# A change to a kernel

A Trainium2 kernel in Tile. Each change is traced through the code before it is run; then its result is given, and at the end why.

## The inputs

From the reference program:

~~~python
D_MODEL = 1024
BATCH = 1
SEQ = 256
DEPTH = 1
GRID_W = 64
CTX_LEN = 256
W_CONV = 1024
CONV_K = 31
W_LRU = 1024
LRU_HEADS = 8
LRU_HEAD_DIM = W_LRU // LRU_HEADS
LRU_CONV_K = 4
LRU_C = 8.0
N_GROUPS = 4
EXPERTS_PER_GROUP = 4
N_EXPERTS = N_GROUPS * EXPERTS_PER_GROUP
TOP_K_IN_GROUP = 2
D_EXPERT = 512
EPS = 1e-6
SPLITS = (W_CONV, 2 * W_CONV, 2 * W_CONV + W_LRU, 2 * W_CONV + 2 * W_LRU, 2 * W_CONV + 2 * W_LRU + D_MODEL)
REC0 = 2 * W_CONV + W_LRU
REC1 = 2 * W_CONV + 2 * W_LRU
IN_COLS = 2 * W_CONV + 2 * W_LRU + 2 * D_MODEL
kernel_name = "hybrid_conformer_rglru_hmoe_prefix_block"
~~~

The reference program's inputs, by name, type and shape:

~~~text
x: float32 [1, 256, 1024]
c: float32 [1, 1024]
ctx: float32 [1, 256, 1024]
c_ctx: float32 [1024]
w_ada: float32 [1, 1024, 6144]
b_ada: float32 [1, 6144]
g_mix: float32 [1, 1024]
w_in: float32 [1, 1024, 6144]
b_in: float32 [1, 6144]
conv_w: float32 [1, 31, 1024]
conv_b: float32 [1, 1024]
ln_g: float32 [1, 1024]
ln_b: float32 [1, 1024]
w_pa: float32 [1, 1024, 1024]
lru_conv_w: float32 [1, 4, 1024]
lru_conv_b: float32 [1, 1024]
w_r_f: float32 [1, 8, 128, 128]
b_r_f: float32 [1, 8, 128]
w_i_f: float32 [1, 8, 128, 128]
b_i_f: float32 [1, 8, 128]
lam_f: float32 [1, 1024]
w_r_b: float32 [1, 8, 128, 128]
b_r_b: float32 [1, 8, 128]
w_i_b: float32 [1, 8, 128, 128]
b_i_b: float32 [1, 8, 128]
lam_b: float32 [1, 1024]
w_pb: float32 [1, 1024, 1024]
w_o: float32 [1, 1024, 1024]
g_ffn: float32 [1, 1024]
w_grp: float32 [1, 1024, 4]
b_grp: float32 [1, 4]
w_er: float32 [1, 1024, 16]
b_er: float32 [1, 16]
w_gate: float32 [1, 16, 1024, 512]
w_up: float32 [1, 16, 1024, 512]
w_down: float32 [1, 16, 512, 1024]
g_final: float32 [1024]
~~~

## The kernel

This version passes the check below. Parts that the changes do not touch are left out, as marked.

~~~python
from contextlib import ExitStack
import concourse.bass as bass
import concourse.tile as tile
from concourse import mybir
from concourse._compat import with_exitstack
F32 = mybir.dt.float32
F32R = mybir.dt.float32r
BF = mybir.dt.bfloat16
I32 = mybir.dt.int32
AF = mybir.ActivationFunctionType
ALU = mybir.AluOpType
AX = mybir.AxisListType
PSUM = bass.MemoryType.PSUM
D = 1024
N = 256
NEXP = 16
FE = 512
EPS = 1e-6
XR0 = 3072
CAP = 64
STATIC = (8, 9, 10, 11)
NB = 15
NT = 8
NS = 2
WARM = (3, 3, 13, 3)
NR = 3
ROW = 96
# ... lines 28 to 31 left out
PLAN = "0:p0 0:w 0:k0 2:a 3:Z 3:b0 3:b1 3:m0 3:m1 4:A00 4:B00 4:F0 5:W0 5:k1 6:k2 8:V 8:m3 8:F1 9:F2 9:g0 9:m2 10:A01 11:W3 13:K0 13:k3 13:F3 14:W1 15:A02 15:X0 15:B01 16:C0 17:K1 17:K2 17:A03 18:K3 19:B02 21:A04 22:p1 23:A05 23:R000 23:U 23:G 24:B03 24:B04 25:R001 25:A06 26:W2 26:R010 28:F6 29:R011 29:F4 29:A07 30:Q00 30:F5 30:E01 30:K4 31:E00 32:F7 32:Q01 32:B05 32:X1 33:K5 34:C1 34:I000 35:K6 35:B06 35:g1 36:K7 37:S000 37:I010 37:A08 38:I001 39:I011 39:N00 40:N01 40:S001 41:S011 42:R100 43:R101 43:B07 43:D0 44:B08 44:A09 44:R110 45:N02 45:R111 45:N03 46:E11 47:N10 47:A10 48:N11 50:S010 50:B09 51:E10 51:A11 51:N12 51:A12 52:B10 53:N13 55:B11 55:Q10 56:I101 56:I100 57:A13 60:T10 61:B12 61:S101 63:Q11 63:S100 64:A14 64:B13 64:I111 65:A15 66:S111 66:I110 67:T11 69:B14 70:S110 71:B15 76:D1 79:T00"
VECS = (("g_mix", 1), ("b_shift", 1), ("b_scale", 1), ("b_half", 5), ("bxr", 1), ("conv_b", 1), ("ln_g", 1), ("ln_b", 1),
        ("lcw", 4), ("lcb", 1), ("lam_f", 1), ("lam_b", 1), ("brf", 1), ("bif", 1), ("brb", 1), ("bib", 1))
VI = {name: sum(n for _, n in VECS[:i]) for i, (name, _) in enumerate(VECS)}
NVEC = sum(n for _, n in VECS)
RANKS = (2, 4, 0, 6, 8)
# ... lines 38 to 40 left out
def hybrid_block(ctx: ExitStack, tc: tile.TileContext, a, out):
    nc = tc.nc
    in_order = [True]
    def io(ins):
        if in_order[0] is True or in_order[0] == ins.ins.engine:
            tc.keep_in_program_order(ins)
        return ins
    V, P, S, T = nc.vector, nc.gpsimd, nc.scalar, nc.tensor
    dma, dma2, dma3 = nc.sync.dma_start, nc.scalar.dma_start, nc.gpsimd.dma_start
    def keep_order(engines, since=0):
        for e in engines:
            before = None
            for ins in nc.cur_bb.bb.instructions[since:]:
                if ins.engine == e.engine:
                    if before is not None:
                        tc.add_manual_dep(ins, before, mybir.DependencyInfo(mybir.DependencyClass.NoSync,
                                                                            mybir.DependencyReason.DATA),
                                          reason="program order")
                    before = ins.name
    def pool(stack, name, side="left", **kw):
        return stack.enter_context(tc.tile_pool(name=name, bufs=1, side=side, **kw))
    cp = pool(ctx, "const")
    bp = pool(ctx, "big")
    wp = pool(ctx, "weights")
    front = ctx.enter_context(ExitStack())
    fp = pool(front, "front")
    ps = ctx.enter_context(tc.tile_pool(name="ps", bufs=1, space=PSUM))
    def big(shape, dt, name):
        return bp.tile(list(shape), dt, name=name, tag="b8", bufs=NB)
    def half(shape, dt=F32, name="t1"):
        return cp.tile(list(shape), dt, name=name, tag="t1", bufs=NS)
    def tmp(shape, dt=F32, name="t2"):
        return cp.tile(list(shape), dt, name=name, tag="t2", bufs=NT)
    def bank(tag, bufs, shape=(128, 512), dt=F32):
        return ps.tile(list(shape), dt, name=tag, tag=tag, bufs=bufs)
    def accum(i):
        return bank(("acca", "accb")[i % 2], 2)
    def misc(shape=(128, 512), dt=F32):
        return bank("misc", 2, shape, dt)
    def side_bank(shape=(128, 512)):
        return bank("side", 2, shape)
    def raw_tile(shape):
        return wp.tile(list(shape), F32, name="raw", tag="raw", bufs=NR)
    def bcast_rows(ap, n):
        return bass.AP(tensor=ap.tensor, offset=ap.offset, ap=[[0, 128], [1, n]])
    def after(ins, event):
        tc.add_manual_dep(ins.ins, event.ins.name,
                          mybir.DependencyInfo(mybir.DependencyClass.NoSync, mybir.DependencyReason.DATA),
                          reason="prefetch order")
    cc = fp.tile([128, 8, 2], F32, name="cc")
    io(dma(cc, a["cond"]))
    vecs = fp.tile([128, 8, NVEC], F32, name="vecs")
    io(dma2(vecs, a["vecs"]))
    xin = big([128, 2, D], F32, "xin")
    xv = a["x"][0].rearrange("(b p) d -> p b d", p=128)
    io(dma(xin, xv))
    jp = tmp([128, 128], I32, name="jp")
    io(P.iota(jp, pattern=[[1, 128]], base=0, channel_multiplier=-1))
    slots0 = cp.tile([128, 129], F32, name="slots0")
    io(P.iota(slots0, pattern=[[1, 129]], base=0, channel_multiplier=0,
           allow_small_or_imprecise_dtypes=True))
    slots = slots0[:, 1:129]
    ident = cp.tile([128, 128], F32, name="ident")
    io(V.tensor_scalar(ident, jp, 0.0, None, op0=ALU.is_equal))
    utri = cp.tile([128, 128], BF, name="utri")
    io(V.tensor_scalar(utri, jp, 0.0, None, op0=ALU.is_gt))
    onesb = cp.tile([128, 128], BF, name="onesb")
    io(V.memset(onesb, 1.0))
    tri4 = cp.tile([128, 4, 4], F32, name="tri4")
    io(V.tensor_tensor(tri4, slots0[:, 0:4, None].to_broadcast([128, 4, 4]),
                       slots0[:, None, 0:4].to_broadcast([128, 4, 4]), op=ALU.is_gt))
    inv = fp.tile([128, 128], F32, name="inv")
    io(V.memset(inv, 1.0 / D))
    bsel = fp.tile([38, 6], F32R, name="bsel")
    io(V.tensor_scalar(bsel, jp[0:38, 0:6], 0.0, None, op0=ALU.is_equal))
    io(V.tensor_scalar(bsel[32:38, :], jp[32:38, 32:38], 0.0, None, op0=ALU.is_equal))
    rsel = fp.tile([128, 4], F32, name="rsel")
    idh = ident.rearrange("p (h i r) -> p h i r", h=2, i=2)
    io(V.tensor_tensor(rsel.rearrange("p (i r) -> p i r", i=2), idh[:, 0, :, 0:2], idh[:, 1, :, 0:2], op=ALU.add))
    th = fp.tile([128, 8, 2], F32, name="th")
    io(S.activation(th, cc, AF.Tanh, scale=0.5))
    sc = fp.tile([128, 8, 32], F32, name="sc")
    io(V.memset(sc, 0.0))
    io(V.scalar_tensor_tensor(th, th, 1.0, cc, op0=ALU.add, op1=ALU.mult))
# ... lines 125 to 127 left out
    def ada_load(n):
        g, k = n // 8 + 1, n % 8
        ada_w[n] = raw_tile([128, 2048])
        dma(ada_w[n], a["w_rows"][g - 1, :, k])
    def ada_step(n):
        g, k = n // 8, n % 8
        if k == 0:
            ada_sum[g] = misc()
        for j in range(4):
            T.matmul(ada_sum[g][32 * j:32 * j + 32, :], sc[:, k], ada_w[n][:, 512 * j:512 * j + 512],
                     start=(k == 0), stop=(k == 7))
    def ada_store(g):
        arow = tmp([128, 512], name="arow")
        S.activation(arow, ada_sum[g], AF.Copy)
        dma(adas[g], arow.rearrange("(j r) c -> j r c", r=32)[:, 0, :])
    wsc, wraw = {}, {}
    def wload(src):
        raw = raw_tile((128, 4, 512))
        io(dma(raw, src))
        return raw
    for s4, c0 in enumerate((1024, 0, 1024, 0)):
        for i in range(2):
            wsc[s4, i] = big([128, 8, 256], F32, "wsc")
            io(dma(wsc[s4, i], a["w_mod"][s4, i]))
        wraw[c0, s4 // 2] = wload(a["w_in"][c0 // 512, s4 // 2])
    MAGIC = 0x5F3759DF
    def rsqrt(m, shape, alloc, e=V):
        y = alloc(shape, "rsy")
        t = alloc(shape, "rst")
        h = alloc(shape, "rsh")
        io(e.tensor_scalar(y.bitcast(I32), m.bitcast(I32), 1, None, op0=ALU.logical_shift_right))
        io(e.tensor_scalar(y.bitcast(I32), y.bitcast(I32), -1, MAGIC, op0=ALU.mult, op1=ALU.add))
        io(e.tensor_scalar(h, m, -0.5, None, op0=ALU.mult))
        n = shape[1]
        for _ in range(3):
            if n == 2:
                for b in range(n):
                    bs = slice(b, b + 1)
                    io(e.scalar_tensor_tensor(t[:, bs], y[:, bs], h[:, bs], y[:, bs], op0=ALU.mult, op1=ALU.mult))
                for b in range(n):
                    bs = slice(b, b + 1)
                    io(e.scalar_tensor_tensor(y[:, bs], t[:, bs], 1.5, y[:, bs], op0=ALU.add, op1=ALU.mult))
            else:
                io(e.tensor_tensor(t, y, y, op=ALU.mult))
                io(e.tensor_tensor(t, t, h, op=ALU.mult))
                io(e.scalar_tensor_tensor(y, t, 1.5, y, op0=ALU.add, op1=ALU.mult))
        return y
    def row_rstd(ssq, name):
        m = cp.tile([128, 2], F32, name=name)
        io(V.tensor_scalar(m, ssq, EPS, None, op0=ALU.add))
        return rsqrt(m, [128, 2], lambda s, n: cp.tile(s, F32, name=name + n))
    xnT = [big([128, 4, 512], F32, f"xnT{i}") for i in range(2)]
    def norm_scaled(si, src):
        xn = big([128, 2, D], F32, "xn")
        ssq = cp.tile([128, 2], F32, name=f"ssq{si}")
        for b in range(2):
            io(S.activation(xn[:, b], src[:, b], AF.Square, scale=1.0 / 32.0, accum_out=ssq[:, b:b + 1]))
        rs = row_rstd(ssq, f"rm{si}")
        for b in range(2):
            io(S.activation(xn[:, b], src[:, b], AF.Copy, scale=rs[:, b:b + 1]))
        return xn
    def norm_turned(si, xn, bs=(0, 1)):
        for b in bs:
            for h in range(2):
                pt = bank("side" if si == 0 and b else "misc", 2, (128, 4, 128))
                for q in range(4):
                    t = 4 * h + q
                    io(T.transpose(pt[:, q, :], xn[:, b, 128 * t:128 * t + 128], ident))
                c0 = 256 * si + 128 * b
                io(V.tensor_copy(xnT[h][:, :, c0:c0 + 128], pt))
# ... lines 198 to 202 left out
    mod = fp.tile([128, 2, 2, 8], F32, name="mod")
    gsc = fp.tile([128, 2, 8], F32, name="gsc")
    def modulate(rr, c0, ts):
        hxs = {}
        for t in ts:
            hxs[t] = tmp([128, 256], name="hxt")
            io(V.tensor_scalar(hxs[t], xnT[t // 4][:, t % 4, c0:c0 + 256], gsc[:, rr, t:t + 1], mod[:, 0, rr, t:t + 1],
                               op0=ALU.mult, op1=ALU.add))
            io(S.activation(hxh[t // 4][:, t % 4, c0:c0 + 256], hxs[t], AF.Copy))
        for t in ts:
            hi, lo = (x[t // 4][:, t % 4, c0:c0 + 256] for x in (hxh, hxl))
            io(V.tensor_tensor(lo, hxs[t], hi.bitcast(F32), op=ALU.subtract))
    def modulation_sums(s4):
        pm = misc((128, 256))
        for i in range(2):
            for k in range(8):
                r = 64 * (k % 2) + 32 * i
                io(T.matmul(pm[r:r + 32, :], sc[:, k], wsc[s4, i][:, k], start=(k < 2), stop=(k > 5)))
        arow = tmp([128, 256], name="arow")
        io(S.copy(arow, pm))
        return arow
    def modulation(s4, arow):
        pa = side_bank((128, 2, 2, 2))
        ts = slice(2 * s4, 2 * s4 + 2)
        for q in range(2):
            io(T.matmul(pa[:, q].rearrange("p i r -> p (i r)"), arow[:, 128 * q:128 * q + 128], rsel,
                        start=True, stop=True))
        io(V.tensor_tensor(mod[:, :, :, ts], pa.rearrange("p q i r -> p i r q"),
                        vecs[:, ts, VI["b_shift"]:VI["b_shift"] + 2].rearrange("p q i -> p i q")[:, :, None].to_broadcast([128, 2, 2, 2]), op=ALU.add))
        io(V.scalar_tensor_tensor(gsc[:, :, ts], mod[:, 1, :, ts], 1.0,
                               vecs[:, None, ts, VI["g_mix"]].to_broadcast([128, 2, 2]), op0=ALU.add, op1=ALU.mult))
        modulate(0, 256, (2 * s4, 2 * s4 + 1))
    def wsplit_half(raw, q):
        w = wp.tile([128, 2, 2, 512], F32R, name="ws", tag="ws", bufs=4)
        src = raw[:, 2 * q:2 * q + 2]
        S.activation(w[:, 0], src, AF.Copy)
        io(V.tensor_tensor(w[:, 1], src, w[:, 0].bitcast(F32), op=ALU.subtract))
        return [(w[:, 0, k], w[:, 1, k]) for k in range(2)]
    def wsplit(raw):
        return wsplit_half(raw, 0) + wsplit_half(raw, 1)
    def mms(ops, start, stop, w=1, paired=False):
        m = len(ops) // 2
        n = [(i, pr) for i in range(len(ops)) for pr in ((0, 0), (0, 1) if w == 0 else (1, 0))] + \
            [(i, (1, 0) if w == 0 else (0, 1)) for i in range(len(ops))]
        first = {i: n.index((i, (0, 0))) for i in range(m)}
        for j, (i, pr) in enumerate(n):
            o, l, r = ops[i]
            ins = io(T.matmul(o, l[pr[0]], r[pr[1]], start=start and first.get(i) == j and not (paired and i % 2),
                              stop=stop and j >= len(n) - m and not (paired and i % 2 == 0)))
        return ins
    last = [None]
    def add_bias(o, bhl, i, stop=False):
        io(T.matmul(o, bsel[:, i:i + 1].to_broadcast([38, 128]), bhl, start=True, stop=stop))
# ... lines 256 to 273 left out
    def tile_of(o, t):
        return o[t // 2][:, 256 * (t % 2):256 * (t % 2) + 256]
    def cut(w, t):
        return [x[:, 128 * t:128 * t + 128] for x in w]
    def hx(kk):
        return [x[kk // 4][:, kk % 4, 256:512] for x in (hxh, hxl)]
    def to_cm(src, alt=False):
        pt = bank("side" if alt else "misc", 2, (128, 4, 128))
        for q in range(4):
            io(T.transpose(pt[:, q, :], src[:, 128 * q:128 * q + 128], ident))
        return pt
    zd = tc.dram_tile([2, 4, 32, 4, 4 * ROW], F32, name="zd")
    z4s, csw, cps = {}, {}, {}
    def conv_fetch(t):
        z4s[t] = big([128, 4 * 4 * ROW], F32, "z4")
        src = zd[t // 4, t % 4].rearrange("c i x -> c (i x)")
        n = 4 * 4 * ROW - 4
        dma3(z4s[t][:, 0:n], bass.AP(tensor=src.tensor, offset=src.offset, ap=[[4 * 4 * ROW, 32], [1, 4], [1, n]]))
    def conv_weights(u):
        csw[u] = big([128, 2, 4, 8, 32], F32, "csw")
        dma(csw[u], a["conv_s"][:, 2 * u:2 * u + 2])
    def conv(t):
        if t % 2 == 0:
            cps[t // 2] = side_bank((128, 2, 256))
        o = cps[t // 2][:, t % 2]
        z = z4s[t].rearrange("p (i r w) -> p i r w", i=4, r=4)
        for m in range(8):
            for i in range(4):
                T.matmul(o[32 * i:32 * i + 32], csw[t // 2][:, t % 2, i, m], z[:, i, :, 4 * m:4 * m + 64],
                         start=(m == 0), stop=(m == 7))
        S.activation(yc[:, t], o, AF.Identity, bias=vec("conv_b", t))
    og = {}
    hb = fp.tile([128, 8, 5], F32, name="hb")
    def glu_tanh(h):
        ths, us = ([tmp([128, 2, 256], name=n) for _ in range(2)] for n in ("th", "us"))
        for t in range(4):
            io(S.activation(ths[t // 2][:, t % 2], tile_of(og[1024 + 512 * h], t), AF.Tanh, scale=0.5,
                            bias=hb[:, 4 * h + t, 1:2]))
        return ths, us
    def glu_half(ts, h):
        for t in range(4):
            io(S.activation(ts[1][t // 2][:, t % 2], tile_of(og[512 * h], t), AF.Identity, scale=0.5,
                            bias=hb[:, 4 * h + t, 0:1]))
    zs = []
    def pads(h):
        zs.append(big([128, 4, 4, ROW], F32, f"zpad{h}"))
        P.memset(zs[h][:, :, :, 0:15], 0.0)
        P.memset(zs[h][:, :, :, 79:ROW], 0.0)
    def glu(h, ts):
        z = zs[h]
        for p in range(2):
            th, us = (x[p].rearrange("p q (r w) -> p q r w", r=4) for x in ts)
            V.scalar_tensor_tensor(z[:, 2 * p:2 * p + 2, :, 15:79], th, 1.0, us, op0=ALU.add, op1=ALU.mult)
        for i in range(4):
            dma3(zd[h, :, :, i].rearrange("t c x -> c t x"), z[32 * i:32 * i + 32].rearrange("c t r w -> c t (r w)"))
    def glu_split(c0, h):
        for q in range(2):
            wglu[c0, 2 * h + q] = wsplit_half(wraw[c0, h], q)
    def glu_product(c0, s4):
        mms([(tile_of(og[c0], t), cut(wglu[c0, s4][k], t), hx(2 * s4 + k)) for k in range(2) for t in range(4)],
            start=(s4 == 0), stop=(s4 == 3), w=0, paired=True)
# ... lines 335 to 337 left out
    def fetch(n):
        if n < 2 * len(cols):
            h, c0 = n % 2, cols[n // 2]
            wraws[n] = wload(a["w_in"][c0 // 512, h])
    def cast(n, q):
        if n < 2 * len(cols):
            wparts[n, q] = wsplit_half(wraws[n], q)
    def product(n, q):
        h, c0 = n % 2, cols[n // 2]
        both = XR0 <= c0 < XR0 + D
        if h + q == 0:
            outs[c0] = [accum(t) for t in range(4 if both else 2)]
        o, w = outs[c0], wparts[n, q]
        ks = [4 * h + 2 * q + k for k in range(2)]
        last[0] = mms([(o[t] if both else tile_of(o, t), cut(w[k % 2], t),
                        (hxh[k // 4][:, k % 4], hxl[k // 4][:, k % 4]) if both else hx(k)) for k in ks for t in range(4)],
                      start=(h + q == 0), stop=(h + q == 2), w=0, paired=not both)
    warm = bank("accb", 2)
    for _ in range(WARM0):
# ... lines 357 to 378 left out
    ct = big([128, 2, D], F32, "ct")
    dma(ct, a["ctx"][0].rearrange("(b p) d -> p b d", p=128))
    fetch(1)
    modulation(3, pms)
    def vec(name, t, off=0):
        i = VI[name] + off
        return vecs[:, t, i:i + 1]
    def c16(name):
        return fp.tile([128, 8, 2], F32, name=name)
# ... lines 388 to 393 left out
        V.scalar_tensor_tensor(ab, mx, 2.0, lam, op0=ALU.mult, op1=ALU.add)
        yield
        V.tensor_scalar(ab, ab, 87.0, None, op0=ALU.min)
# ... lines 397 to 422 left out
        V.tensor_tensor(ee, ee, sx, op=ALU.mult)
        yield
        V.tensor_scalar(zz, ee, 2.0, None, op0=ALU.add)
# ... lines 426 to 428 left out
        V.tensor_tensor(zz, zz, ee, op=ALU.mult)
        yield
        V.tensor_tensor(z2, zz, zz, op=ALU.mult)
# ... lines 432 to 439 left out
        V.tensor_tensor(pol, pol, zz, op=ALU.mult)
        yield
        V.scalar_tensor_tensor(pol, pol, 2.0, mx, op0=ALU.mult, op1=ALU.add)
# ... lines 443 to 445 left out
        V.tensor_scalar(p4, pol, 4.0, None, op0=ALU.mult)
# ... lines 447 to 457 left out
    def some_constants():
        for _ in range(23):
            next(consts, None)
    def router_weights():
        dma(wr, a["w_route"])
        dma(br20, bcast_rows(a["b_route"], 20))
    cns = []
    wex = (a["w_gate"][0], a["w_up"][0], a["w_down"][0])
    PAT = "b" * (sum(L0) + sum(L1)) + "r" * NR + "wwww" + "b" * L2
    groups = [("s", 0, 4)] + [("d", r, 4 if r == 8 else 2) for r in RANKS]
    chunks = []
    for g, (_, _, ne) in enumerate(groups):
# ... lines 470 to 474 left out
    nxt = [0, 0]
    eps = []
    def chunk_tile(m):
        nxt[1] += 1
        kind = PAT[(nxt[1] - 1) % len(PAT)]
        if kind == "b":
            return big([128, m, 2048 // m], F32, "ew")
        tag, bufs = {"r": ("raw", NR), "w": ("ws", 4)}[kind]
        return wp.tile([128, m, 2048 // m], F32, name="ew", tag=tag, bufs=bufs)
    def load_chunk(p, key, i, h, kk, idx=None):
        m = kk // 2
        t = wt[p, key, i, h] = chunk_tile(m)
        if idx is None:
            src = wex[key][STATIC[groups[p][1] + i]].rearrange("(p k) c -> p k c", k=kk)
            return dma(t, src[:, m * h:m * h + m, :])
        return P.indirect_dma_start(out=t.rearrange("p k c -> p (k c)"), out_offset=None,
                                    in_=wex[key].rearrange("e (r k) c -> (e r) (k c)", k=m),
                                    in_offset=bass.IndirectOffsetOnAxis(ap=idx[:, i, h:h + 1], axis=0))
    def next_items():
        pd = eps[0].tile([128, 2, 2], F32, name="pd", tag="pd", bufs=2)
        wd = eps[0].tile([128, 2, 2], F32, name="wd", tag="wd", bufs=2)
        idx = eps[0].tile([128, 2, 2], I32, name="idx", tag="idx", bufs=2)
        for i in range(2):
            m = eps[0].tile([128, 1], F32, name="im", tag="im", bufs=2)
            sel = eps[0].tile([128, 16], F32, name="isel", tag="isel", bufs=2)
            q = eps[0].tile([128, 2, 16], F32, name="iq", tag="iq", bufs=2)
# ... lines 501 to 514 left out
    def load(n, event=None):
        for c in chunks[nxt[0]:nxt[0] + n]:
            kind, r, ne = groups[c[0]]
            ins = load_chunk(*c, idx=None if kind == "s" else idxd[:, r:r + ne])
            if event is not None:
                after(ins, event)
            nxt[0] += 1
    yc = big([128, 8, 256], F32, "yc")
# ... lines 523 to 526 left out
    def gate_weights(g):
        gws[g] = big([128, 2, 2, 4, 128], F32, "gw")
        for d in range(2):
            for m in range(2):
                dma(gws[g][:, d, m], wrec[d][m][4 * g:4 * g + 4].rearrange("h i j -> i h j"))
    def branch_in(g):
        o = outs[XR0 + 512 * g]
        xrs[g] = [tmp([128, 2, 256], name="xr") for _ in range(4)]
        for t in range(4):
            S.activation(xrs[g][t].rearrange("p s n -> p (s n)"), o[t], AF.Identity, bias=vec("bxr", 4 * g + t))
    def branch_conv(g):
        xc = xcs[g] = big([128, 4, 2, 256], F32, "xc")
        for t in range(4):
            ct_ = 4 * g + t
            xr = xrs[g][t]
            S.activation(xc[:, t], xr, AF.Identity, scale=vec("lcw", ct_, 2), bias=vec("lcb", ct_))
            for j, (o0, o1) in ((0, (2, 256)), (1, (1, 256)), (3, (0, 255))):
                xo = xc[:, t, :, o0:o1]
                V.scalar_tensor_tensor(xo, xr[:, :, o0 + j - 2:o1 + j - 2], vec("lcw", ct_, j), xo,
                                       op0=ALU.mult, op1=ALU.add)
    def gate_product(g, d, m, t, dst):
        o1 = side_bank()
        T.matmul(o1, gws[g][:, d, m, t], xcs[g][:, t].rearrange("p s n -> p (s n)"), start=True, stop=True)
        i = VI["brf"] + 2 * d + m
        S.activation(dst, o1, AF.Sigmoid, bias=vecs[:, 4 * g + t, i:i + 1])
    def decay(g, d, ts):
        if 0 in ts:
            las[g, d] = big([128, 4, 512], F32, "la")
            lts[g, d] = big([128, 4, 512], F32, "lt")
        la, lt = las[g, d], lts[g, d]
        for t in ts:
            gate_product(g, d, 0, t, la[:, t])
            S.activation(lt[:, t], la[:, t], AF.Tanh, scale=p4[:, 4 * g + t, d:d + 1])
    def exps(g, d):
        for t in range(4):
            la = las[g, d][:, t]
            S.activation(la, la, AF.Exp, scale=n8[:, 4 * g + t, d:d + 1])
    def roots(g, d):
        S.activation(lts[g, d], lts[g, d], AF.Sqrt)
    def drive(g, d, ts):
        la, lt, xc = las[g, d], lts[g, d], xcs[g]
        for t in ts:
            sg = tmp([128, 512])
            gate_product(g, d, 1, t, sg)
            V.tensor_tensor(sg, sg, xc[:, t].rearrange("p s n -> p (s n)"), op=ALU.mult)
            V.scalar_tensor_tensor(lt[:, t], la[:, t], 1.0, lt[:, t], op0=ALU.add, op1=ALU.mult)
            V.tensor_tensor(lt[:, t], lt[:, t], sg, op=ALU.mult)
# ... lines 574 to 590 left out
    def gelu(h, part):
# ... lines 592 to 594 left out
        for p in range(2):
            y, q2 = gel[h][0][p], gel[h][1][p]
            if part == 0:
                for t in range(2 * p, 2 * p + 2):
                    S.activation(y[:, 256 * (t % 2):256 * (t % 2) + 256], tile_of(oy, t), AF.Identity, scale=0.5,
                                 bias=hb[:, 4 * h + t, 2:3])
                S.activation(q2, y, AF.Square)
# ... lines 602 to 604 left out
            if part == 2:
                S.activation(q2, q2, AF.Tanh, scale=2 * 0.7978845608028654)
            if part == 3:
                V.scalar_tensor_tensor(gT[:, 4 * h + 2 * p:4 * h + 2 * p + 2].rearrange("p t n -> p (t n)"), q2, 1.0, y,
                                       op0=ALU.add, op1=ALU.mult)
    def gate_end(i, h):
        if i not in tg:
            tg[i] = big([128, 8, 256], F32, f"tga{i}")
        for t in range(4):
            S.activation(tg[i][:, 4 * h + t], tile_of(outs[4096 + 1024 * i + 512 * h], t), AF.Tanh, scale=0.5,
                         bias=hb[:, 4 * h + t, 3 + i:4 + i])
    gates = {}
    def glu1(part):
        if part == 0:
            gates[1] = glu_tanh(1)
        elif part == 1:
            glu_half(gates[1], 1)
        else:
            glu(1, gates[1])
    parts = ((0, 1), (2, 3))
    actions = {
        "V": lambda: glu1(0), "U": lambda: glu1(1), "G": lambda: glu1(2), "Z": lambda: glu(0, gs),
        "X": branch_in, "C": branch_conv, "E": exps, "Q": roots, "N": gelu, "T": gate_end,
        "R": lambda g, d, i: decay(g, d, parts[i]), "I": lambda g, d, i: drive(g, d, parts[i]),
        "S": lambda g, d, i: scan(g, d, parts[i]),
        "F": conv_fetch, "W": conv_weights, "K": conv,
        "a": lambda: cns.append(norm_scaled(0, ct)), "b": lambda b: norm_turned(0, cns[0], (b,)),
        "m": lambda t: modulate(1, 0, (2 * t, 2 * t + 1)), "p": pads, "g": gate_weights, "k": lambda i: some_constants(),
        "w": router_weights, "A": lambda *n: ada_load(int("%d%d" % n)), "B": lambda *n: ada_step(int("%d%d" % n)),
        "D": ada_store}
    todo = {}
    for where, what in (w.split(":") for w in PLAN.split()):
        todo.setdefault(int(where), []).append((actions[what[0]], [int(x) for x in what[1:]]))
    def do(n, i):
        for f, args in todo.get(4 * n + i, ()):
            f(*args)
    wr = cp.tile([128, 8, 20], F32, name="wr")
    br20 = cp.tile([128, 20], F32, name="br20")
# ... lines 643 to 663 left out
    for t in range(0, 8, 2):
        S.activation(mh[:, t:t + 2], prods[t // 2], AF.Copy)
        P.tensor_tensor(ml[:, t:t + 2], prods[t // 2], mh[:, t:t + 2].bitcast(F32), op=ALU.subtract)
    xt = big([128, 2, D], F32, "xt")
    after(dma(xt, xv), last[0])
    ev_hx = last[0]
    load(sum(L0), ev_hx)
# ... lines 671 to 680 left out
    lm = tmp([128, 256], name="lm")
    V.tensor_scalar(lm, pvr, EPS, None, op0=ALU.add)
    ly = rsqrt(lm, [128, 256], lambda s, n: tmp(s, name=n))
    ah = big([128, 8, 256], F32R, "ah")
    al = big([128, 8, 256], F32R, "al")
    for t in range(8):
        V.tensor_tensor(yc[:, t], yc[:, t], ly, op=ALU.mult)
        w2 = tmp([128, 256])
        S.activation(w2, yc[:, t], AF.Identity, scale=lnh[:, t, 0:1], bias=lnh[:, t, 1:2])
        t2 = tmp([128, 256])
        S.activation(t2, w2, AF.Tanh)
        V.scalar_tensor_tensor(t2, t2, 1.0, w2, op0=ALU.add, op1=ALU.mult)
        S.activation(ah[:, t], t2, AF.Copy)
        P.tensor_tensor(al[:, t], t2, ah[:, t].bitcast(F32), op=ALU.subtract)
    mg = tg[1]
    def pair(x, p):
        return x[:, 2 * p:2 * p + 2].rearrange("p t n -> p (t n)")
# ... lines 698 to 706 left out
    gt2 = cp.tile([128, D], F32, name="gt2")
    rows6, brow6, gain6 = (tmp([6, 512], name=n) for n in ("rows6", "brow6", "gain6"))
    V.memset(gain6, 1.0)
    after(dma(gain6[4:6], a["g_ffn"][0].rearrange("(h c) -> h c", c=512)), ev_pb)
    bada = a["b_ada"][0, 2048:6144]
    for i, r in enumerate((0, 3, 2)):
        for dst, src in ((brow6, bada), (rows6, adv)):
            after(dma(dst[2 * i:2 * i + 2], src[1024 * r:1024 * r + 1024].rearrange("(h c) -> h c", c=512)), ev_pb)
    one6 = cp.tile([6, 1], F32, name="one6")
    V.tensor_tensor(one6, ident[0:6, 4:5], ident[0:6, 5:6], op=ALU.add)
    V.tensor_tensor(rows6, rows6, brow6, op=ALU.add)
    V.scalar_tensor_tensor(rows6, rows6, one6, gain6, op0=ALU.add, op1=ALU.mult)
    bhl = tmp([38, 512], F32R, name="bhl")
    V.tensor_scalar(bhl, slots0[0:38, 0:1].to_broadcast([38, 512]), 0.0, None, op0=ALU.mult)
    S.activation(bhl[0:6, :], rows6, AF.Copy)
    V.tensor_tensor(bhl[32:38, :], rows6, bhl[0:6, :].bitcast(F32), op=ALU.subtract)
    for i, dst in enumerate((gt1, gt2, sc2)):
        for h in range(2):
            po = side_bank()
            add_bias(po, bhl, 2 * i + h, True)
            S.activation(dst[:, 512 * h:512 * h + 512], po, AF.Copy)
    gf8 = cp.tile([8, 128], F32, name="gf8")
    after(dma(gf8, a["g_final"].rearrange("(k c) -> k c", c=128)), ev_pb)
    sh8 = cp.tile([128, 8], F32, name="sh8")
    shb = cp.tile([128, 8], F32, name="shb")
    for dst, src in ((shb, bada), (sh8, adv)):
        after(dma(dst, src[1024:2048].rearrange("(p k) -> p k", k=8)), ev_pb)
    V.tensor_tensor(sh8, sh8, shb, op=ALU.add)
    shk = tmp([8, 128], name="shk")
    shkb = tmp([8, 128], name="shkb")
    for dst, src in ((shkb, bada), (shk, adv)):
        after(dma(dst, src[1024:2048].rearrange("(k p) -> k p", p=128)), ev_pb)
    V.tensor_tensor(shk, shk, shkb, op=ALU.add)
    psh = side_bank((128, 8))
    T.transpose(psh, shk, ident[0:8, 0:8])
    shT = cp.tile([128, 8], F32, name="shT")
# ... lines 743 to 746 left out
    V.tensor_tensor(br20, br20, psr, op=ALU.add)
    gh = big([128, 8, 256], F32R, "gh")
    gl = big([128, 8, 256], F32R, "gl")
    for h in range(2):
        oa = project((ah, al), a["w_pa"], 512 * h)
        load(L1[3 + h], last[0])
        for p in range(2 * h, 2 * h + 2):
            t2 = tmp([128, 512])
            V.scalar_tensor_tensor(t2, pair(tg[0], p), 1.0, oa[p % 2], op0=ALU.add, op1=ALU.mult)
            V.tensor_tensor(pair(mg, p), pair(mg, p), t2, op=ALU.add)
            S.activation(pair(gh, p), pair(mg, p), AF.Copy, scale=0.5)
            V.scalar_tensor_tensor(pair(gl, p), pair(mg, p), 0.5, pair(gh, p).bitcast(F32), op0=ALU.mult, op1=ALU.subtract)
    ssq2 = cp.tile([128, 2, 2], F32, name="ssq2")
    xsh = big([128, 2, 8, 128], F32R, "xsh")
    xsl = big([128, 2, 8, 128], F32R, "xsl")
    lg20 = cp.tile([128, 2, 20], F32, name="lg20")
    def stay_warm(n):
        t = accum(1)
        for _ in range(n):
            pin(T.matmul(t, xsh[:, 0, 0, 0:1].to_broadcast([128, 128]), xsh[:, 0, :, 0:64], start=True, stop=True))
    def low_part(b, h, e=V):
        ps_ = slice(64 * h, 64 * h + 64)
        return e.tensor_tensor(xsl[:, b, :, ps_], xks[b, h].rearrange("t (p k) -> t k p", k=8), xsh[:, b, :, ps_].bitcast(F32), op=ALU.subtract)
    plg = [None, None]
# ... lines 771 to 773 left out
    def turn(b, h):
        xsT = tmp([128, 4, 128], name="xsT")
        pin(S.activation(xsT, pts.pop((b, h)), AF.Copy))
        return xsT
    def logits(b, h, xsT):
        for k in range(4 * h, 4 * h + 4):
            pin(T.matmul(plg[b], xsT[:, k % 4], wr[:, k], start=(k == 0), stop=(k == 7)))
    def high_part(b, h):
        return S.activation(xsh[:, b, :, 64 * h:64 * h + 64], xks[b, h].rearrange("t (p k) -> t k p", k=8), AF.Copy)
    def turn_first():
        for b in range(2):
            pts[b, 0] = to_cm(xks[b, 0])
    def logits_first():
        for b in range(2):
            plg[b] = side_bank((128, 20))
            logits(b, 0, turn(b, 0))
    in_order[0] = T.engine
    for h in range(2):
        hs = slice(512 * h, 512 * h + 512)
        oo = project((gh, gl), a["w_o"], 512 * h, turned=False, between=(turn_first, logits_first) if h else None)
        for b in range(2):
            t2 = tmp([128, 512])
            fix = pin if h else lambda ins: ins
            fix(V.tensor_tensor(t2, oo[b], gt1[:, hs], op=ALU.mult))
            fix(V.tensor_tensor(xt[:, b, hs], xt[:, b, hs], t2, op=ALU.add))
            xks[b, h] = xs = tmp([128, 512], name="xs")
            x_ins = fix(V.tensor_tensor(xs, xt[:, b, hs], sc2[:, hs], op=ALU.mult))
            fix(S.activation(t2, xt[:, b, hs], AF.Square, scale=1.0 / 32.0, accum_out=ssq2[:, b, h:h + 1]))
            if h:
                pts[b, h] = to_cm(xs)
# ... lines 804 to 816 left out
    ep = pool(ctx, "experts")
    eps.append(ep)
    load(NR + 4)
    rp = pool(front, "route", side="right")
    C2 = 2 * CAP
    ms2 = cp.tile([128, 2], F32, name="ms2")
    after(V.scalar_tensor_tensor(ms2, ssq2[:, :, 0], EPS, ssq2[:, :, 1], op0=ALU.add, op1=ALU.add), x_ins)
    r2 = rsqrt(ms2, [128, 2], lambda s, n: cp.tile(s, F32, name="r2" + n))
    r2s = [r2[:, b:b + 1] for b in range(2)]
    for b in range(2):
        V.scalar_tensor_tensor(lg20[:, b], plg[b], r2s[b], br20, op0=ALU.mult, op1=ALU.add)
    def small(shape, name, dt=F32):
        return rp.tile([128] + shape, dt, name=name)
    def onehot(dst, at, n, first=False):
        m = at.shape[2]
        for b in range(2):
            ins = V.tensor_tensor(dst[:, b].rearrange("t (e s) -> t e s", s=n),
                                  slots[:, None, 0:n].to_broadcast([128, m, n]),
                                  at[:, b, :, None].to_broadcast([128, m, n]), op=ALU.is_equal)
            if first:
                pin(ins)
    gathered_at = [None]
    fixed = [False]
    def fix(ins):
        return pin(ins) if fixed[0] else ins
    def gather(dst, sg, ns, kb, first=False):
        pr = side_bank((128, ns))
# ... lines 844 to 846 left out
        if first:
            pin(S.activation(rb, pr, AF.Copy))
        else:
            V.tensor_copy(rb, pr)
        terms = [(src, b) for src in (xsh, xsl) for b in range(2)]
        for k0 in range(0, 8, kb):
            pt = bank("accb", 2, (128, kb, ns)) if first and k0 // kb % 2 else misc((128, kb, ns))
            ks = range(k0, k0 + kb)
            for i, k in [(i, k) for i in range(4) for k in ks] if first else [(i, k) for k in ks for i in range(4)]:
                src, b = terms[i]
                fix(T.matmul(pt[:, k - k0], src[:, b, k, :], sg[:, b], start=(i == 0 and not (first and k > k0)),
                             stop=(i == 3 and not (first and k < ks[-1]))))
            gathered_at[0] = V.tensor_tensor(dst[:, k0:k0 + kb], pt, rb[:, None].to_broadcast([128, kb, ns]), op=ALU.mult)
            for k in range(k0, k0 + kb):
                S.activation(dst[:, k], dst[:, k], AF.Identity, bias=sh8[:, k:k + 1])
    def slots_of(*parts, first=False):
        ns = sum(n * at.shape[2] for at, n in parts)
        sg = tmp([128, 2, ns], F32R, name="sg")
        c = 0
        for at, n in parts:
            onehot(sg[:, :, c:c + n * at.shape[2]], at, n, first)
            c += n * at.shape[2]
        return sg
    def gathered(sg, first=False):
        ns = sg.shape[2]
        hg = big([128, 8, ns], F32, "hg")
        gather(hg, sg, ns, 512 // ns, first)
        return sg, hg
# ... lines 875 to 881 left out
    pin(V.tensor_tensor(rk, rk, eq, op=ALU.add))
    place = small([10, 4], "place")
    pin(V.tensor_reduce(place, rk, op=ALU.add, axis=AX.X))
# ... lines 885 to 901 left out
    pos = ep.tile([128, 2, 16], F32, name="pos")
# ... lines 903 to 910 left out
    after(V.tensor_reduce(gmx, gl4, op=ALU.max, axis=AX.X), gathered_at[0])
    gd = small([2, 4], "gd")
    V.tensor_tensor(gd, gl4, gmx[:, :, None].to_broadcast([128, 2, 4]), op=ALU.subtract)
    S.activation(gd, gd, AF.Tanh, scale=-0.5)
    V.tensor_scalar(gd, gd, 1.0, None, op0=ALU.add)
    V.reciprocal(gd, gd)
    pg = small([2], "pg")
    V.tensor_reduce(pg, gd, op=ALU.add, axis=AX.X)
    V.tensor_scalar(pg, pg, 2.0, -4.0, op0=ALU.mult, op1=ALU.add)
    V.reciprocal(pg, pg)
    V.tensor_scalar(pg, pg, 0.25, None, op0=ALU.mult)
# ... lines 922 to 926 left out
    V.tensor_reduce(dd, es, op=ALU.add, axis=AX.X)
    S.activation(dd, dd, AF.Tanh, scale=-0.5)
    V.tensor_tensor(sgn, sgn, dd[:, :, :, None].to_broadcast(e44), op=ALU.mult)
    V.tensor_tensor(sgn, two[:, :, 1:5], sgn, op=ALU.subtract)
    gp = small([2, 4], "gp")
    V.tensor_tensor(gp, goh, pg[:, :, None].to_broadcast([128, 2, 4]), op=ALU.mult)
    w16 = ep.tile([128, 2, 16], F32, name="w16")
    V.tensor_tensor(w16.rearrange("t b (g e) -> t b g e", g=4), sgn, gp[:, :, :, None].to_broadcast(e44), op=ALU.mult)
    iota16 = ep.tile([128, 16], F32, name="iota16")
    P.iota(iota16, pattern=[[1, 16]], base=-16, channel_multiplier=0, allow_small_or_imprecise_dtypes=True)
    row0 = ep.tile([128, 2], F32, name="row0")
    P.iota(row0, pattern=[[1, 2]], base=4096, channel_multiplier=2, allow_small_or_imprecise_dtypes=True)
    def rows12(m):
        return m[:, None].to_broadcast([128, 12, 16])
# ... lines 941 to 948 left out
    V.tensor_reduce(rank, gr, op=ALU.add, axis=AX.X)
# ... lines 950 to 955 left out
    idxd = ep.tile([128, 12, 2], I32, name="idxd")
    V.scalar_tensor_tensor(idxd, ids[:, :, None].to_broadcast([128, 12, 2]), 256.0,
                           row0[:, None].to_broadcast([128, 12, 2]), op0=ALU.mult, op1=ALU.add)
    posd = ep.tile([128, 2, 14], F32, name="posd")
    wd12 = ep.tile([128, 2, 12], F32, name="wd12")
    selb = sel[:, None].to_broadcast([128, 2, 12, 16])
    for src, dsts in ((pos, ((posd[:, :, 0:2], 0), (posd[:, :, 4:14], 2))), (w16, ((wd12, 0),))):
        V.tensor_tensor(sq, selb, src[:, :, None].to_broadcast([128, 2, 12, 16]), op=ALU.mult)
        for dst, r in dsts:
            V.tensor_reduce(dst, sq[:, :, r:r + dst.shape[2]], op=ALU.add, axis=AX.X)
    V.tensor_scalar(posd[:, :, 2:4], posd[:, :, 0:2], -float(CAP), None, op0=ALU.add)
    done = small([16], "done")
    V.tensor_scalar(done, rank, 2.0, float(CAP), op0=ALU.is_lt, op1=ALU.mult)
    V.tensor_scalar(done, done, float(CAP), None, op0=ALU.add)
    few = small([16], "few")
    V.tensor_scalar(few, rank, 8.0, -float(CAP // 2), op0=ALU.is_ge, op1=ALU.mult)
    V.tensor_tensor(done, done, few, op=ALU.add)
    rem = ep.tile([128, 16], F32, name="rem")
    V.tensor_tensor(rem, pc[:, 2], done, op=ALU.subtract)
    posl = ep.tile([128, 2, 16], F32, name="posl")
    V.tensor_tensor(posl, pos, done[:, None].to_broadcast([128, 2, 16]), op=ALU.subtract)
    more = small([4, 16], "more")
    for j in range(4):
        V.tensor_scalar(more[:, j], rem, float(CAP * j), None, op0=ALU.is_gt)
    cf = small([1], "cf")
    V.tensor_reduce(cf, more.rearrange("t j e -> t (j e)"), op=ALU.add, axis=AX.X)
    cint = ep.tile([128, 1], I32, name="cint")
    V.tensor_copy(cint, cf)
    front.close()
    load(L2)
    gfin = pool(ctx, "late").tile([128, D], F32, name="gfin")
    def count(i):
        return nc.values_load(cint[0:1, i:i + 1], min_val=0, max_val=N)
    def to_slots(st, sg):
        pst = misc((128, 2, 128))
        for b in range(2):
            fix(T.transpose(pst[:, b, :], sg[:, b].bitcast(F32), ident))
        V.tensor_copy(st, pst)
    def swiglu(t1, ac, g, u, n):
        S.activation(t1[:n], g, AF.Tanh, scale=0.5)
        V.scalar_tensor_tensor(t1[:n], t1[:n], 1.0, g, op0=ALU.add, op1=ALU.mult)
        V.tensor_tensor(ac[:n].rearrange("s k p -> s p k"), t1[:n].rearrange("s (p k) -> s p k", k=4),
                        u.rearrange("s (p k) -> s p k", k=4), op=ALU.mult)
    def scatter(od, st, ws, sums):
        steps = []
        for c in range(2):
            yv = tmp([128, 512], name="yv")
            V.scalar_tensor_tensor(yv, od[c], ws, gt2[:, 512 * c:512 * c + 512], op0=ALU.mult, op1=ALU.mult)
            if sums:
                ops = [(st.bitcast(F32), yv)]
            else:
                yh, yl = (tmp([128, 512], F32R, name=n) for n in ("yh", "yl"))
                S.activation(yh, yv, AF.Copy)
                V.tensor_tensor(yl, yv, yh.bitcast(F32), op=ALU.subtract)
                ops = [(st, yh), (st, yl)]
            steps.append((c, ops, sums))
        return steps
    def add(c, ops, sums):
        cs = slice(512 * c, 512 * c + 512)
        for b in range(2):
            po = side_bank()
            for i, (s_, y) in enumerate(ops):
                fix(T.matmul(po, s_[:, b, :], y, start=(i == 0), stop=(i == len(ops) - 1)))
            V.tensor_tensor(xt[:, b, cs], xt[:, b, cs], po, op=ALU.add)
            if sums:
                square(b, c)
    left = []
    def add_left(n):
        for _ in range(min(n, len(left))):
            add(*left.pop(0))
    ssq3 = cp.tile([128, 2, 2], F32, name="ssq3")
    def square(b, h):
        t2 = tmp([128, 512])
        S.activation(t2, xt[:, b, 512 * h:512 * h + 512], AF.Square, scale=1.0 / 32.0, accum_out=ssq3[:, b, h:h + 1])
    def up(p, ne, key, sls, o, at=()):
        n = 128 // ne
        for k in range(8):
            for j, sl in enumerate(sls):
                for i in range(ne):
                    fix(T.matmul(o[j][n * i:n * i + n, :], sl(i, k), wt[p, key, i, k // 4][:, k % 4, :],
                                 start=(k == 0), stop=(k == 7)))
            if k % 4 == 3 and p < 8:
                load(ne)
            if k in at:
                add_left(1)
    def down(p, ne, at, od, final=True):
        n = 128 // ne
        for h in range(2):
            for c in range(2):
                for k in (2 * h, 2 * h + 1):
                    for i in range(ne):
                        fix(T.matmul(od[c][n * i:n * i + n, :], at[:, k, n * i:n * i + n],
                                     wt[p, 2, i, h][:, k % 2, 512 * c:512 * c + 512], start=(k == 0), stop=(k == 3)))
                if 2 * h + c > 0:
                    add_left(1)
            if final and p < 8:
                load(ne)
    def turned(ac, n):
        pt = misc((128, 4, 128))
        for q in range(4):
            fix(T.transpose(pt[:, q, :n], ac[:n, q, :], ident[:n, :n]))
        return pt[:, :, :n]
    def slot_weights(sg, w):
        ne = w.shape[2]
        n = 128 // ne
        ws = eps[0].tile([128, 1], F32, name="ws", tag="ws", bufs=3)
        pw = side_bank((128, ne))
        for b in range(2):
            fix(T.matmul(pw, sg[:, b].bitcast(F32), w[:, b], start=(b == 0), stop=(b == 1)))
        for i in range(ne):
            V.tensor_copy(ws[n * i:n * i + n], pw[n * i:n * i + n, i:i + 1])
        return ws
    def run(p, ne, sls, places, at=()):
        og, ou = ([bank(t, 2) for t in places] for _ in range(2))
        up(p, ne, 0, sls, og, at)
        up(p, ne, 1, sls, ou)
        acs = []
        for g, u in zip(og, ou):
            t1, ac = tmp([128, 512], name="t1"), tmp([128, 4, 128], name="ac")
            swiglu(t1, ac, g, u, 128)
            acs.append(ac)
        return acs
    def finish(p, ne, ac, sg, w, place, final=True, sums=False):
        st = half([128, 2, 128], F32R, name="st")
        to_slots(st, sg)
        ws = slot_weights(sg, w)
        at = tmp([128, 4, 128], name="at")
        S.activation(at, turned(ac, 128), AF.Copy)
        od = [bank(place, 2) for _ in range(2)]
        down(p, ne, at, od, final)
        left.extend(scatter(od, st, ws, sums))
    def columns(hg, e0, step, n):
        return lambda i, k: hg[:, k, e0 + step * i:e0 + step * i + n]
    def extra_pair():
        pd, wd, idx = next_items()
        sg, hg = gathered(slots_of((pd, C2)))
        s2 = tmp([128, 2, 2, CAP], F32R, name="s2")
        V.tensor_copy(s2, sg.rearrange("t b (i s) -> t b i s", i=2)[:, :, :, 0:CAP].bitcast(F32))
        s2 = s2.rearrange("t b i s -> t b (i s)")
        nxt[1] = sum(L0) + sum(L1)
        for c in chunks[24:36]:
            load_chunk(8, *c[1:], idx=idx)
        finish(8, 2, run(8, 2, [columns(hg, 0, C2, CAP)], ["acca"])[0], s2, wd, "accb", sums=True)
        add_left(2)
    free, places_of = ["acca", "accb"], []
    for p, (kind, r, _) in enumerate(groups):
        two = (kind, r) == ("d", 0)
        next_two = p + 1 < len(groups) and groups[p + 1][0:2] == ("d", 0)
        if two:
            places_of.append((["acca", "accb"], ["accb", "acca"]))
            free = ["accb", "acca"]
        else:
            places_of.append((free[0:1], ["misc" if next_two else free[1]]))
    def group(p, parts):
        kind, r, ne = groups[p]
        w = (wst if kind == "s" else wd12)[:, :, r:r + ne]
        first, later = places_of[p]
        acs = run(p, ne, [columns(hg, c, 128 // ne, 128 // ne) for _, hg, c in parts], first,
                  (1, 2) if len(parts) > 1 else (2, 5))
        def rest():
            for j, (sg, _, c) in enumerate(parts):
                finish(p, ne, acs[j], sg[:, :, c:c + 128], w, later[j], j == len(parts) - 1,
                       p + 1 == len(groups) and j == len(parts) - 1)
        return rest
    wst = w16[:, :, STATIC[0]:STATIC[0] + 4]
    places = {0: ((posd[:, :, 0:4], CAP),),
              2: ((posd[:, :, 4:8], CAP),),
              6: ((posd[:, :, 8:10], CAP), (posd[:, :, 10:14], CAP // 2))}
    slot_of = {("s", 0): ("s", 0), ("d", 0): (0, 0), ("d", 2): (2, 0), ("d", 4): (2, C2),
               ("d", 6): (6, 0), ("d", 8): (6, C2)}
    made = {"s": qs}
    ready = {}
    def slots_for(p):
        key = slot_of[groups[p][0:2]][0]
        if key not in made:
            ready[key] = slots_of(*places[key])
    def parts_of(p):
        kind, r, _ = groups[p]
        key, c = slot_of[kind, r]
        if key not in made:
            made[key] = gathered(ready[key])
        return [(*made[key], x) for x in ((0, C2) if (kind, r) == ("d", 0) else (c,))]
    def gains():
        for h in range(2):
            pg_ = side_bank()
            for k in range(4):
                fix(T.matmul(pg_[:, 128 * k:128 * k + 128], ident[0:8, 4 * h + k:4 * h + k + 1].to_broadcast([8, 128]),
                             gf8, start=True, stop=True))
            S.activation(gfin[:, 512 * h:512 * h + 512], pg_, AF.Copy)
    parts = parts_of(0)
    for p in range(len(groups)):
        if p + 1 < len(groups):
            slots_for(p + 1)
        then = group(p, parts)
        if p + 1 == len(groups):
            gains()
        else:
            parts = parts_of(p + 1)
        then()
    add_left(2)
    fixed[0] = False
    with tc.If(count(0) > 0):
        extra_pair()
        with tc.If(count(0) > 2):
            extra_pair()
            with tc.If(count(0) > 4):
                extra_pair()
                with tc.If(count(0) > 6):
                    extra_pair()
                    with tc.If(count(0) > 8):
                        extra_pair()
    ms3 = cp.tile([128, 2], F32, name="ms3")
    V.scalar_tensor_tensor(ms3, ssq3[:, :, 0], EPS, ssq3[:, :, 1], op0=ALU.add, op1=ALU.add)
    ov_ = out[0].rearrange("(b p) d -> p b d", p=128)
    xg = [tmp([128, 512], name="xg") for _ in range(4)]
    for h in range(2):
        hs = slice(512 * h, 512 * h + 512)
        P.tensor_tensor(xg[h], xt[:, 0, hs], gfin[:, hs], op=ALU.mult)
    r3 = rsqrt(ms3, [128, 2], lambda s, n: cp.tile(s, F32, name="r3" + n))
    for h in range(2):
        hs = slice(512 * h, 512 * h + 512)
        V.scalar_tensor_tensor(xg[2 + h], xt[:, 1, hs], r3[:, 1:2], gfin[:, hs], op0=ALU.mult, op1=ALU.mult)
        dma(ov_[:, 1, hs], xg[2 + h])
        S.activation(xg[h], xg[h], AF.Copy, scale=r3[:, 0:1])
        dma2(ov_[:, 0, hs], xg[h])
_INS = ["x", "ctx", "b_ada", "w_r_f", "w_i_f", "w_r_b", "w_i_b", "g_ffn",
        "w_gate", "w_up", "w_down", "g_final"]
def kernel(**inputs):
    import numpy as _np
    import concourse.bacc as _bacc
    from concourse.bass_utils import run_bass_kernel_spmd as _run
    nc = _bacc.Bacc("TRN2", target_bir_lowering=False, num_devices=1)
    arrays, aps = {}, {}
    for name in _INS:
        v = _np.ascontiguousarray(inputs[name])
        arrays[f"in_{name}_dram"] = v
        aps[name] = nc.dram_tensor(f"in_{name}_dram", v.shape, mybir.dt.from_np(v.dtype), kind="ExternalInput").ap()
    cw = _np.zeros((32, 4, 8, 4, 8, 32), _np.float32)
    taps = _np.zeros((32, D), _np.float32)
    taps[:31] = inputs["conv_w"][0]
    taps = taps.reshape(8, 4, 8, 4, 32)
    for c in range(32):
        cw[c, :, :, :, :, c] = taps[..., c].transpose(1, 2, 3, 0)
    cw = cw.reshape(128, 8, 4, 8, 32)
    arrays["in_conv_s_dram"] = cw
    aps["conv_s"] = nc.dram_tensor("in_conv_s_dram", cw.shape, F32, kind="ExternalInput").ap()
    by_name = dict(g_mix=inputs["g_mix"][0], b_shift=inputs["b_ada"][0, 0:D], b_scale=inputs["b_ada"][0, D:2 * D],
                   b_half=[inputs["b_in"][0, i:i + D] for i in (0, D, 2 * D, 4 * D, 5 * D)],
                   bxr=inputs["b_in"][0, XR0:XR0 + D], conv_b=inputs["conv_b"][0], ln_g=inputs["ln_g"][0],
                   ln_b=inputs["ln_b"][0], lcw=inputs["lru_conv_w"][0], lcb=inputs["lru_conv_b"][0],
                   lam_f=inputs["lam_f"][0], lam_b=inputs["lam_b"][0], brf=inputs["b_r_f"][0], bif=inputs["b_i_f"][0],
                   brb=inputs["b_r_b"][0], bib=inputs["b_i_b"][0])
    vs = _np.concatenate([_np.asarray(by_name[k]).reshape(n, D) for k, n in VECS])
    route = _np.concatenate([inputs["w_grp"][0], inputs["w_er"][0]], 1)
    blocks = {k: inputs[k][0].reshape(2, 4, 128, -1, 512).transpose(3, 0, 2, 1, 4) for k in ("w_in", "w_pa", "w_pb", "w_o")}
    ada = inputs["w_ada"][0].reshape(128, 8, 6 * D)
    for name, v in (*blocks.items(),
                    ("w_mod", ada[:, :, 0:2 * D].reshape(128, 8, 2, 4, 256).transpose(3, 2, 0, 1, 4)),
                    ("w_rows", ada[:, :, 2 * D:].reshape(128, 8, 2, 2 * D).transpose(2, 0, 1, 3)),
                    ("vecs", vs.reshape(NVEC, 8, 128).transpose(2, 1, 0)),
                    ("cond", _np.stack([inputs["c"][0], inputs["c_ctx"]], 1).reshape(128, 8, 2)),
                    ("w_route", route.reshape(8, 128, 20).transpose(1, 0, 2)),
                    ("b_route", _np.concatenate([inputs["b_grp"][0], inputs["b_er"][0]]))):
        arrays[f"in_{name}_dram"] = v = _np.ascontiguousarray(v)
        aps[name] = nc.dram_tensor(f"in_{name}_dram", v.shape, F32, kind="ExternalInput").ap()
    out = nc.dram_tensor("out_0_dram", (1, N, D), F32, kind="ExternalOutput").ap()
    with tile.TileContext(nc, schedule_with_timeline_sim=True) as tc:
        hybrid_block(tc, aps, out)
    r = _run(nc, [arrays], core_ids=[0])
    return r.results[0]["out_0_dram"]
~~~

## The check

Each version is built for the chip and then run in the instruction-level simulator with its race detector on. The run must end, and the outputs must be finite and agree with the reference within bounds. A version can fail by a data race, a semaphore race, a deadlock, NaN or inf, wrong values, a read of memory that it has not written, or a refusal by the build. The simulator fills memory that was never written with NaN and refuses most reads of bytes that still belong to an earlier tile. Tile gives a tile its slot at its first write; tiles of one tag take their slots in the order in which the code first writes them, while other ready work may be reordered; a deadlock over slots is found when the kernel is built.

## Change 1, to the kernel above

~~~diff
--- before.py
+++ after.py
@@ -1154,6 +1154,22 @@
         then()
     add_left(2)
     fixed[0] = False
+    ov_ = out[0].rearrange("(b p) d -> p b d", p=128)
+    xg = big([128, 2, D], F32, "xg")
+    ms3 = cp.tile([128, 2], F32, name="ms3")
+    tiles3 = {}
+    def small3(shape, n):
+        if n not in tiles3:
+            tiles3[n] = cp.tile(shape, F32, name="r3" + n)
+        return tiles3[n]
+    def final_norm():
+        V.tensor_tensor(xg[:, 0, 0:512], xt[:, 0, 0:512], gfin[:, 0:512], op=ALU.mult)
+        V.scalar_tensor_tensor(ms3, ssq3[:, :, 0], EPS, ssq3[:, :, 1], op0=ALU.add, op1=ALU.add)
+        r3 = rsqrt(ms3, [128, 2], small3)
+        S.activation(xg[:, 0, 0:512], xg[:, 0, 0:512], AF.Copy, scale=r3[:, 0:1])
+        for b, hs in ((1, slice(0, 512)), (1, slice(512, 1024)), (0, slice(512, 1024))):
+            V.scalar_tensor_tensor(xg[:, b, hs], xt[:, b, hs], r3[:, b:b + 1], gfin[:, hs], op0=ALU.mult, op1=ALU.mult)
+    final_norm()
     with tc.If(count(0) > 0):
         extra_pair()
         with tc.If(count(0) > 2):
@@ -1164,20 +1180,10 @@
                     extra_pair()
                     with tc.If(count(0) > 8):
                         extra_pair()
-    ms3 = cp.tile([128, 2], F32, name="ms3")
-    V.scalar_tensor_tensor(ms3, ssq3[:, :, 0], EPS, ssq3[:, :, 1], op0=ALU.add, op1=ALU.add)
-    ov_ = out[0].rearrange("(b p) d -> p b d", p=128)
-    xg = [tmp([128, 512], name="xg") for _ in range(4)]
-    for h in range(2):
+        final_norm()
+    for b, h in ((0, 0), (1, 0), (1, 1), (0, 1)):
         hs = slice(512 * h, 512 * h + 512)
-        P.tensor_tensor(xg[h], xt[:, 0, hs], gfin[:, hs], op=ALU.mult)
-    r3 = rsqrt(ms3, [128, 2], lambda s, n: cp.tile(s, F32, name="r3" + n))
-    for h in range(2):
-        hs = slice(512 * h, 512 * h + 512)
-        V.scalar_tensor_tensor(xg[2 + h], xt[:, 1, hs], r3[:, 1:2], gfin[:, hs], op0=ALU.mult, op1=ALU.mult)
-        dma(ov_[:, 1, hs], xg[2 + h])
-        S.activation(xg[h], xg[h], AF.Copy, scale=r3[:, 0:1])
-        dma2(ov_[:, 0, hs], xg[h])
+        dma(ov_[:, b, hs], xg[:, b, hs])
 _INS = ["x", "ctx", "b_ada", "w_r_f", "w_i_f", "w_r_b", "w_i_b", "g_ffn",
         "w_gate", "w_up", "w_down", "g_final"]
 def kernel(**inputs):
~~~

### Trace

1. The diff, in order.
   - Hunk 1, before the Ifs: `ov_` moves up. `xg` becomes one `big([128, 2, D], F32, "xg")` under tag `b8` (15 slots, 8 KiB per partition), in place of four `tmp` tiles of tag `t2`.
   - Hunk 1: `ms3` moves up. `tiles3` and `small3` cache the three `rsqrt` tiles `r3rsy`, `r3rst`, `r3rsh` in `cp`.
   - Hunk 1: `final_norm` is defined and called once, reading `xt`, `ssq3`, `gfin` and writing `ms3`, the r3 tiles and `xg`.
   - Hunk 2: the old tail with its GpSimd multiplies and two DMA queues goes. `final_norm()` is called again inside the outermost If, after the nested Ifs. Four stores follow, all from `nc.sync`.

2. Is `ssq3` complete when the first `final_norm` reads it? The last group calls `finish` with `sums` true, so `left` gains two steps, c=0 and c=1. Each runs `square(b, c)` for b=0 and b=1. The previous group's two steps are popped first by `up` (`at` = (2, 5)), since `left.pop(0)` is first in, first out. Then `add_left(2)` pops the last two. The columns [b, h] written are (0,0), (1,0), (0,1), (1,1), which are all four. `final_norm` is traced after that, so `ms3` reads written bytes.

3. Are `xt` and `gfin` complete there? All eight `xt` additions of the last group are traced before their squares. `gains()` runs when `p + 1 == len(groups)`, before the last `then()`, and fills `gfin` 0:512 and 512:1024. Both columns are written before the call.

4. Does the first `final_norm` cover all of `xg`? The first `V.tensor_tensor` writes (b=0, 0:512) and ScalarE scales that quarter in place by `r3[:, 0:1]`. The loop then writes (1, 0:512), (1, 512:1024) and (0, 512:1024), scaled by `r3[:, b:b + 1]`. That is four quarters, each multiplied by `gfin` and the row factor exactly once. The final loop stores (0,0), (1,0), (1,1), (0,1), and `ov_[:, b, hs]` matches `xg[:, b, hs]`: [128, 512] on both sides.

5. Second call: could a quarter be scaled twice? The (0, 0:512) quarter is scaled in place, so a second scaling of the old value would be wrong. The second call starts again with `V.tensor_tensor(xg[:, 0, 0:512], xt[:, 0, 0:512], gfin...)`, which overwrites it with an unscaled product. The other three quarters are rebuilt from `xt`. No residue of the first call survives.

6. Does the second call see new sums? `extra_pair` ends with `finish(8, 2, ..., sums=True)` and `add_left(2)`. With `left` empty on entry, the two steps are popped in order, each adding to `xt` and calling `square`, whose accumulator output goes to `ssq3[:, b, h:h + 1]`. For one pair, the sums are those after that pair. For three pairs, the third pair's squares come last. The second call sits at the indentation of the first `extra_pair()`, so it runs for every count above 0, after whatever inner blocks ran. For count 0 it is skipped, `xt` has not changed, and the first call's result stands.

7. The r3 tiles. Would a second `rsqrt` allocate a second set in `cp` with `bufs=1`, waiting on tiles that still have a reader? `small3` returns the cached tile for "rsy", "rst" and "rsh", so there is no second allocation. On reuse, `y` is rewritten first from `m` by the shift, `h` from `m`, and `t` from `y` and `h` before its read. With n = 2 the loop runs three iterations over columns 0 and 1. `ms3` is likewise rewritten from `ssq3` first. Names are as before, so `cp` holds the same tiles.

8. Slots of `b8`. Can `xg` obtain one, and do the extra pairs still fit while it is held? Seen live here are `xt`, `xsh` and `xsl` (the latter two for later gathers). The last group's chunks and its `hg` are released by its own matmuls, none of which depends on `xg`. `xg` comes after every static-path `b8` tile in write order, so waiting for those matmuls cannot form a cycle. Inside one pair come `hg` and 12 chunks. `nxt[1]` is reset so that the kinds are 3 "r", 4 "w", and the remaining 5 "b" (a wrap of `PAT` would also give "b"). The need is 3 + 1 (`xg`) + 1 (`hg`) + 5 = 10, below 15. The next nested pair can wait for this pair's matmuls, which precede it. No slot deadlock follows.

9. Space. `xg` shares the 8 KiB `b8` slots: 2 * 1024 * 4 = 8192 bytes. Tag `t2` loses users and nothing else grows. Holding `xg` through the Ifs does not touch `t2`, so the pairs have all eight `tmp` slots.

10. Ordering across the If. `xg`, `ms3` and the r3 tiles are written before, conditionally inside, and `xg` is read by DMA afterwards. Both branches leave valid bytes, and all accesses are to Tile tiles, whose dependencies are tracked. On the first path, `square` inside the If overwrites `ssq3` after `ms3` read it, and the pair adds into `xt` after VectorE read it. These write-after-read pairs are on tracked tiles too. No raw semaphore or critical section is involved.

11. Does `io` inside the If add a bad order? `rsqrt` wraps its instructions in `io`. The last printed assignment is `in_order[0] = T.engine`, under which VectorE instructions are not pinned. Lines 804 to 816 are left out and could alter it, but a VectorE program order would agree with the data order here.

12. Engines and operands. The removed GpSimd multiply becomes VectorE with two SBUF inputs, both starting at partition 0, so the quadrant hang condition of the Trainium skill's page "VectorE: DVE Perf Modes" has no such instruction. ScalarE takes a [128, 1] scale. No new operand is in PSUM. `dma` on sync moves float32 to float32, so no cast. The four stores have disjoint destinations and need no order among themselves. The waits that went with `dma2` belonged to removed tiles only.

13. Weighing: no certain fault is found. The riskiest new access is the conditional rewrite of `xg`, with its in-place scaled quarter, between an unconditional write and the final DMA read. It is closed by the opening `V.tensor_tensor(xg[:, 0, 0:512], xt...)` and by Tile's tracking of the same tile. What remains is the long-held `b8` slot, counted at 10 of 15. The forecast is that the version passes.

Verdict before the run: it passes the check (chance of passing: 88 in 100).

### Result

The version deadlocked.

~~~text
DeadlockException: Deadlock detected!
Tile hg_5501 (needed by I-5462, BassTileConditionalBlock from kernel.py::1175) is waiting for a slot of tag 'b8' of pool 'big' (bufs=15); only 4 of that tag's slots are held (by xg_5166, xsh_3426, xsl_3427, xt_2733), but this control-flow block can't start until as many are free as its body uses.
If the tiles on a line above must be live at the same time, raise bufs= for their tag or give some of them another tag.
  line 1228, in kernel: with tile.TileContext(nc, schedule_with_timeline_sim=True) as tc:
~~~

## Trying a fix

The message names `hg_5501`, tag `b8` and the block at line 1175; by the first hunk's numbering that is `with tc.If(count(0) > 2):`. Four of 15 slots are held, so 11 are free and the body wants more. Without the change only `xt`, `xsh` and `xsl` stay held there, and 12 free slots sufficed; so the body takes 12, equal to two pairs of one `hg` and five "b" chunks. Step 8 counted one pair and let the next wait. The change's `xg = big(...)` is written before the Ifs and read by the final stores, so no wait can release it. A repair must hold no rotating slot across the Ifs; holding quarters in `t2` would repeat the risk. Row factors in `cp` can stay early.

~~~diff
--- before.py
+++ after.py
@@ -1156,5 +1156,4 @@
     fixed[0] = False
     ov_ = out[0].rearrange("(b p) d -> p b d", p=128)
-    xg = big([128, 2, D], F32, "xg")
     ms3 = cp.tile([128, 2], F32, name="ms3")
     tiles3 = {}
@@ -1164,11 +1163,7 @@
         return tiles3[n]
     def final_norm():
-        V.tensor_tensor(xg[:, 0, 0:512], xt[:, 0, 0:512], gfin[:, 0:512], op=ALU.mult)
         V.scalar_tensor_tensor(ms3, ssq3[:, :, 0], EPS, ssq3[:, :, 1], op0=ALU.add, op1=ALU.add)
-        r3 = rsqrt(ms3, [128, 2], small3)
-        S.activation(xg[:, 0, 0:512], xg[:, 0, 0:512], AF.Copy, scale=r3[:, 0:1])
-        for b, hs in ((1, slice(0, 512)), (1, slice(512, 1024)), (0, slice(512, 1024))):
-            V.scalar_tensor_tensor(xg[:, b, hs], xt[:, b, hs], r3[:, b:b + 1], gfin[:, hs], op0=ALU.mult, op1=ALU.mult)
-    final_norm()
+        return rsqrt(ms3, [128, 2], small3)
+    r3 = final_norm()
     with tc.If(count(0) > 0):
         extra_pair()
@@ -1184,5 +1179,7 @@
     for b, h in ((0, 0), (1, 0), (1, 1), (0, 1)):
         hs = slice(512 * h, 512 * h + 512)
-        dma(ov_[:, b, hs], xg[:, b, hs])
+        xg = tmp([128, 512], name="xg")
+        V.scalar_tensor_tensor(xg, xt[:, b, hs], r3[:, b:b + 1], gfin[:, hs], op0=ALU.mult, op1=ALU.mult)
+        dma(ov_[:, b, hs], xg)
 _INS = ["x", "ctx", "b_ada", "w_r_f", "w_i_f", "w_r_b", "w_i_b", "g_ffn",
         "w_gate", "w_up", "w_down", "g_final"]
~~~

At the nested Ifs `b8` is again held only by `xt`, `xsh` and `xsl`, leaving 12 slots. The early row factors and their recomputation in the outer If remain, in cached `cp` tiles that need no rotating slot. After the Ifs four `t2` tiles hold the products, as many as in the passing kernel. The remaining risk is the conditional rewrite of `ms3` and the r3 tiles, which the first run's deadlock may have kept from view; Tile tracks them, so passing is likely. Chance of passing: 92 in 100.

The patched version passed the check.

The run confirms that ending `xg`'s hold across the Ifs removes the deadlock; it was not run on a chip. The patch cures the fault for the check. "so the body takes 12" is inferred: the message prints no demand, and which tiles the passing kernel holds there was not shown. The block at line 1175 holds four pairs, so "equal to two pairs" is only a matching number and does not explain the 12. "A repair must hold no rotating slot across the Ifs" is too strong: the message also offers a larger `bufs=` or another tag, and neither was run. Given up are the `gfin` products before the Ifs. Another place for the early products, untested, is a `tc.dram_tile`.

## Why change 1 failed

The rule comes from the message: a conditional block starts only when enough slots of a tag are free for what its body uses, though not always as many as a plain sum of the tiles written in it. Here `xg`, written before the block at line 1175 and read after it, takes its slot out of that supply for the block's whole duration. Before the change the `t2` tiles of the result were first written after all the Ifs, so no result tile was held across a block.

On a chip. The build stops while the instructions are being ordered, so no program exists and nothing reaches a chip.

The trace in hindsight. Step 8 went wrong: "The need is 3 + 1 (`xg`) + 1 (`hg`) + 5 = 10, below 15", followed by "The next nested pair can wait for this pair's matmuls, which precede it". It assumed that one pair's need was enough because slots recycle inside an If body. The figure of 10 counts a single pair, so it is no bound for a block that holds further nested pairs. The printed code has five nested `extra_pair()` calls, with `xg` written before them and read after them. That pointed to asking what a block reserves before it starts, and whether the passing kernel had a slot to spare there. Step 13 repeated "counted at 10 of 15" among its closing reasons and is false with it. Step 9's bytes were right but bore only on slot size. Step 3 miscounts: the last group makes four additions to `xt`, two in each of its two steps, not eight; its conclusion stands. The patched version keeps the early row factors in their own `cp` tiles, which shows that work before the Ifs was not itself the fault.

To carry over. When a change keeps a tile of a shared tag live across a Tile If, count the free slots at the block's start against what its body, nested blocks included, uses, not against one pair's peak. A plain sum of the tiles written in the body is too strict: the four pairs in the named block, at six `b8` tiles each, write 24, and the kernel passes with 15 slots.
